# A change to a kernel

A Trainium2 kernel in raw Bass. Each change is traced through the code before it is run; then its result is given, and at the end why.

## The inputs

From the reference program:

~~~python
D_MODEL = 2048
BATCH = 1
SEQ = 256
DEPTH = 1
MIX_WIDTH = D_MODEL
POOL_WIDTH = MIX_WIDTH // 2
POOL_WINDOWS = (2, 4, 8, 16)
POOL_GROUP = POOL_WIDTH // len(POOL_WINDOWS)
ATTN_WIDTH = MIX_WIDTH - POOL_WIDTH
HEAD_DIM = 128
N_HEADS = ATTN_WIDTH // HEAD_DIM
DILATED_PATTERNS = ((128, 1), (512, 4), (2048, 16))
MAX_WINDOW = max(w for w, _ in DILATED_PATTERNS)
Q_BLOCK = 128
IN_WIDTH = POOL_WIDTH + 3 * ATTN_WIDTH
D_FF = 4 * D_MODEL
NORM_EPS = 1e-6
N_BRANCH = 4
BRANCH_WIDTH = 512
EPS = 1e-6
N_MOD = 6
DA_HEADS = 4
DA_QK_DIM = 64
DA_V_DIM = 128
N_BUCKETS = 32
MAX_DISTANCE = 128
ML_HEADS = 4
ML_DIM = 128
ML_CONV = 4
GLA_HEADS = 4
GLA_DK = 64
GLA_DV = 128
GLA_RANK = 16
GLA_TAU = 16.0
CHUNK = 64
S5_CH = 16
S5_GROUPS = BRANCH_WIDTH // S5_CH
S5_STATE = 64
FFN_HIDDEN = -(-(8 * D_MODEL) // (3 * 256)) * 256
DA_QK_W = DA_HEADS * 2 * DA_QK_DIM
DA_V_W = DA_HEADS * DA_V_DIM
ML_W = ML_HEADS * ML_DIM
GLA_K_W = GLA_HEADS * GLA_DK
GLA_V_W = GLA_HEADS * GLA_DV
def setup_inputs(seed=0):
    out = dict(first_inputs(seed))
    for name, value in second_inputs(seed + 1).items():
        if name != "x":
            out[name + "_2"] = value
    return out
def setup_inputs(seed=0):
    import zlib
    import numpy as np
    out = dict(_drawn_inputs(seed))
    spreads = {}
    factors = {'ada_b_2': 3.315,
     'norm_g_2': 7.569,
     'gla_ba_2': 6.012,
     's5_a_re_2': 64.0,
     's5_a_im_2': 64.0,
     's5_log_dt_2': 64.0,
     's5_b_re_2': 64.0,
     's5_b_im_2': 64.0,
     's5_c_re_2': 64.0,
     's5_c_im_2': 64.0,
     's5_glu_b_2': 64.0,
     'b_gate_2': 36.443,
     'rel_bias_2': 7.784}
    for name, (base, spread) in spreads.items():
        noise = np.random.default_rng([zlib.crc32(name.encode()), seed]).standard_normal(out[name].shape)
        drawn = base * np.exp(spread * noise) if base else spread * noise
        out[name] = __import__('jax').numpy.asarray(drawn.astype(out[name].dtype))
    for name, factor in factors.items():
        out[name] = (out[name] * factor).astype(out[name].dtype)
    return out
~~~

## The kernel

This version passes the check below. Parts that the changes do not touch are left out, as marked.

~~~python
from contextlib import ExitStack
import numpy as np
import concourse.bass as bass
from concourse import mybir
F32 = mybir.dt.float32
F32R = mybir.dt.float32r
ALU = mybir.AluOpType
ACT = mybir.ActivationFunctionType
AX_X = mybir.AxisListType.X
P = 128
S = 256
D = 2048
KT = D // P
TT = S // P
EPS = 1e-6
NEG = -1e30
UK = 2
COLS = 512
FT = COLS // P
RAW = 4
LEAD = 4
# ... lines 22 to 27 left out
R_IN, R_OUT, R_MLP, R_IN2, R_GATE, R_OUT2, R_FFN = 0, 8, 12, 44, 56, 76, 80
# ... lines 29 to 33 left out
POOL_WINDOWS = (2, 4, 8, 16)
POOL_PAD = max(POOL_WINDOWS)
# ... lines 36 to 38 left out
IN_ORDER = (2, 4, 6, 3, 5, 1, 0, 7)
POOL_ORDER = (2, 3, 0, 1)
SCORES_AT = (25, 28, 31, 34, 41, 44, 47, 50)
TURN_LATER = 4
BR_HEADS = 4
DA_DIM = 64
DA_SCALE = float(DA_DIM) ** -0.5
N_BUCKETS, MAX_DISTANCE = 32, 128
# ... lines 47 to 60 left out
N_SMALL = 7
# ... lines 62 to 77 left out
SMALL_K = KT // SMALL_UNITS
# ... lines 79 to 95 left out
CONST = {}
# ... lines 97 to 116 left out
VEC_COLS = (len(VEC_GROUPS) - 1) * P + VEC_ROWS[-1]
# ... lines 118 to 144 left out
    for at, col, n in ((0, COL_GATES, BR_HEADS), (32, COL_GATES + BR_HEADS, BR_HEADS), (64, COL_GLA_A, GLA_RANK)):
# ... lines 146 to 149 left out
    cols = [w[:, in2_col(c):in2_col(c) + COLS].reshape(UA // 2, WIDE_K, P, 2, WIDE_COLS).transpose(3, 0, 2, 1, 4) for c in WIDE]
    return np.stack(cols).reshape(len(WIDE), UA, P, UK, COLS)
def shape_constants():
# ... lines 153 to 155 left out
    for qt, (at, keys) in enumerate(((0, P), (P, S))):
# ... lines 157 to 160 left out
        c["count"][:, at:at + keys] = n
        c["dist"][:, at:at + keys] = np.where(n > 0, -d, NEG)
    j, t = np.arange(P)[:, None], np.arange(P)[None, :]
    for i, level in enumerate(GLA_LEVELS):
# ... lines 165 to 171 stand in the diff
    for h in range(BR_HEADS):
        c["rowsel"][h, h * P:(h + 1) * P] = 1.0
    n = S - 1 - np.arange(384)
    exact = N_BUCKETS // 2
    large = exact + (np.log(np.maximum(n, 1) / exact) / np.log(MAX_DISTANCE / exact) * (N_BUCKETS - exact)).astype(int)
    bucket = np.where(n < exact, n, np.minimum(large, N_BUCKETS - 1))
    for i in range(384):
        if n[i] >= 0:
            c["rowsel"][64 + bucket[i], i] = 1.0
# ... lines 181 to 195 stand in the diff
    ctx = ExitStack()
    def sb(name, shape, dt=F32):
        return ctx.enter_context(nc.sbuf_tensor(name, shape, dt))
    sem = {n: ctx.enter_context(nc.semaphore(n)) for n in SEMS}
    x_in = [ctx.enter_context(nc.semaphore(f"x_in{i}")) for i in range(4)]
    raw_landed = [ctx.enter_context(nc.semaphore(f"raw_landed{i}")) for i in range(RAW)]
    ada_landed = [ctx.enter_context(nc.semaphore(f"ada_landed{i}")) for i in range(ADA_RING)]
    drained = [sem["drained0"], sem["drained1"]]
    const = sb("const", [P, CONST_COLS])
    vecs = sb("vecs", [P, VEC_COLS])
    x = sb("x", [P, KT, S])
    hop = sb("hop_part", [P, KT, 2, S], F32R)
    hop_hi, hop_lo = hop[:, :, 0], hop[:, :, 1]
    hid_hi = sb("hid_hi_part", [P, 2, FT, S], F32R)
    hid_lo = sb("hid_lo_part", [P, 2, FT, S], F32R)
    w_raw = sb("w_raw", [P, RAW, UK, COLS])
    w_hi = sb("w_hi", [P, LEAD, UK, COLS], F32R)
# ... lines 213 to 215 left out
    ones = sb("ones", [P, P])
    var, std, rstd = (sb(n, [P, S]) for n in ("var", "std", "rstd"))
    cs = sb("cs", [P, KT])
# ... lines 219 to 222 left out
    gain_rows = arena[:, 71, 0:P]
    sums = sb("token_sums", [P, 6, TT, 4])
    tok_var, tok_guess, tok_inv = (sb(n, [P, 6 * TT]) for n in ("tok_var", "tok_guess", "tok_inv"))
# ... lines 226 to 228 left out
    lam_s = sb("lam_s", [P, 8])
    bias_all = sb("bias_table", [P, BR_HEADS])
    BROWS = slice(64, 64 + N_BUCKETS + 1)
    bias_table = bias_all[BROWS, :]
# ... lines 233 to 236 left out
    BT = sb("BT", [P, TT, BR_HEADS])
    s5c = [sb(n, [P, 16, S5_CH]) for n in ("s5c_re", "s5c_im")]
    s5pow = [sb(n, [P, 8, 16]) for n in ("s5pow_re", "s5pow_im")]
    s5v = sb("s5v", [P, 16, 16])
# ... lines 241 to 247 stand in the diff
        at, w = CONST[name]
        return const[0:rows, at + lo:at + (w if n is None else lo + n)]
    def vec(name, i=0, n=1):
        g, r, k = VEC[name]
        return vecs[:, g * P + r + i:g * P + r + i + n]
    def T(t, n=None):
        return arena[:, t, :] if n is None else arena[:, t:t + n, :]
# ... lines 255 to 281 left out
    def span(t, off, n):
        return arena[:, :, :].rearrange("p a b -> p (a b)")[:, t * S + off:t * S + off + n]
# ... lines 284 to 304 left out
    w_in, w_out, w_up, w_down = (units(a[n][0]) for n in ("w_in", "w_out", "w_up", "w_down"))
# ... lines 306 to 309 left out
    NORM_TILES, NORM_DST = {1: 8, 2: 8}, {1: 0, 2: 8}
    NORM_SQ, NORM_T = {1: 16, 2: 32}, {1: 0, 2: 8}
# ... lines 312 to 315 left out
    NORM_BANK = PS[4][:, 0:S]
    block = ctx.enter_context(nc.Block())
    @block.sync
    def _(sp):
        def load_x(i):
            k0, k1 = X_PIECES[i]
            sp.dma_start(T(XT + k0, k1 - k0), x_by_dim[:, k0:k1]).then_inc(x_in[i], 16)
        def load_tokens(c):
            sp.dma_start(x_tok[:, :, part(c)],
                         a["x"][0][:, part(c)].rearrange("(t p) d -> p t d", p=P)).then_inc(sem["tokens_in"], 16)
        def load(R, j, src, cond=True):
            if cond:
                sp.wait_ge(sem["lo_ready"], R * 8 + (j - RAW + 1))
            sp.dma_start(w_raw[:, j % RAW], src).then_inc(raw_landed[j % RAW], 16)
        def load_gate_rows(g):
            sp.wait_ge(sem["gate_bias"], g + 1)
            row = a["b_gate_2"][0][g // 4:g // 4 + 1, part(g % 4)]
            for at in (0, 32):
                sp.dma_start(gate_raw[at:at + 1, :], row).then_inc(sem["gate_rows_in"], 16)
        def ada(slots, j, g, col):
            for i, u in enumerate(slots):
                if u + ADA_AHEAD == j:
                    k = i % KT
                    more = (g if isinstance(g, int) else 1) + i // KT > 0 or k >= ADA_RING
                    if more:
                        sp.wait_ge(sem["ada_used"], (g + i // KT) * KT + (k - ADA_RING + 1))
                    sp.dma_start(span(ADA_SLOTS, (k % ADA_RING) * ADA_COLS, ADA_COLS),
                                 ada_w[k, :, col(i // KT)]).then_inc(ada_landed[k % ADA_RING], 16)
# ... lines 344 to 354 stand in the diff
                    continue
                ada(ADA_FIRST, 4 * UA * g + j, G_IN, ada_cols(G_IN))
                c = IN_ORDER[4 * g + j // UA]
                load(R_IN + 4 * g, j, w_in[j % UA, :, :, c * COLS:(c + 1) * COLS])
                if g == 0 and 5 <= j < 9:
                    load_tokens(j - 5)
                if (g, j) == (0, 9):
                    sp.dma_start(const[:], consts).then_inc(sem["const_in"], 16)
# ... lines 363 to 390 left out
            sp.wait_ge(sem["lo_ready"], in2_before(3, q))
# ... lines 392 to 402 left out
                    sp.wait_ge(sem["lo_ready"], in2_before(c, q))
# ... lines 404 to 442 left out
        for t in range(TT):
            for c in range(4):
                sp.wait_ge(sem["res_ready"], 4 + 4 * t + c + 1)
                sp.dma_start(out[0, t * P:(t + 1) * P, part(c)], LAST_TOK[:, t, part(c)]).then_inc(sem["stored"], 16)
        sp.wait_ge(sem["stored"], 16 * 8)
    @block.tensor
    def _(pe):
        def mm(o, w, r, start=True, stop=True):
            return nc.tensor.matmul(o, w, r, start=start, stop=stop, skip_group_check=True)
        def unit(R, j, s, hi, lo, k0, first, last, ftiles=FT):
            pe.wait_ge(sem["lo_ready"], R * 8 + (j + 1))
            slot = j % LEAD
            for f in range(ftiles):
                o = SETS[s][f // 2][:, (f % 2) * S:(f % 2 + 1) * S]
                cols = slice(f * P, (f + 1) * P)
                for k in range(UK):
                    mm(o, w_hi[:, slot, k, cols], hi[:, k0 + k], start=first and k == 0 and f % 2 == 0, stop=False)
                    mm(o, w_hi[:, slot, k, cols], lo[:, k0 + k], start=False, stop=False)
                    m = mm(o, w_lo[:, slot, k, cols], hi[:, k0 + k], start=False, stop=last and k == UK - 1)
            m.then_inc(sem["unit_done"], 1)
# ... lines 463 to 475 stand in the diff
                for k in range(UK):
                    m = mm(o, w_lo[:, slot, k, cols], hop_hi[:, UK * j + k], start=False, stop=last and k == UK - 1)
            m.then_inc(sem["unit_done"], 1)
        def token_unit(R, j, s, hi, lo, k0, first, last):
            pe.wait_ge(sem["lo_ready"], R * 8 + (j + 1))
# ... lines 481 to 487 left out
            m.then_inc(sem["unit_done"], 1)
        def token_half(j, s, t, hi, lo, k0, first, last, keep=0):
# ... lines 490 to 512 left out
        def wide_chunk(c, between):
            for q in range(UA):
# ... lines 515 to 517 left out
                pe.wait_ge(sem["lo_ready"], in2_done(c, q))
                wh, wl = (flat(w[:, q % LEAD]).rearrange("p (k n) -> p k n", k=WIDE_K) for w in (w_hi, w_lo))
                for f in range(2):
                    o = SETS[i % 2][f]
                    cols = slice(f * P, (f + 1) * P)
                    for k in range(WIDE_K):
                        mm(o[:], wh[:, k, cols], flat(hop[:, k0 + k]), start=k0 + k == 0, stop=False)
# ... lines 525 to 536 stand in the diff
        def turn_chunk(n, c, src, banks):
            for f in range(FT):
                for t in range(TT):
                    m = nc.tensor.transpose(PS[banks[f // 2]][:, ((f % 2) * TT + t) * P:((f % 2) * TT + t + 1) * P],
                                            src[:, t, c * COLS + f * P:c * COLS + (f + 1) * P], ident)
            m.then_inc(sem["x_turned"], 1)
        def turn_hidden(src, m, sig, count):
            pe.wait_ge(sig, count)
# ... lines 545 to 570 left out
        def pool_product(groups, banks):
            pool_w = T(32, 8)
            pe.wait_ge(sem["pool_w_in"], 16)
            for g, bank in zip(groups, banks):
                pe.wait_ge(sem["pooled"], POOL_ORDER.index(g) + 1)
# ... lines 576 to 579 left out
                m.then_inc(sem["pool_psum"], 1)
        def first_mixer(u):
            if u == 14:
# ... lines 583 to 596 stand in the diff
                        pe.wait_ge(sem["bias_copied"], 1)
                    for p in ((0, 1, 2) if h == 0 else (3, 4) if h == 4 else ()):
                        stored(p)
# ... lines 600 to 612 left out
            if u == 57:
# ... lines 614 to 617 left out
                pool_product(POOL_ORDER[0:2], (4, 5))
            if u == 59:
                pe.wait_ge(sem["mod_ready"], G_IN + 1)
# ... lines 621 to 627 stand in the diff
            early_unit(q, 0, q == UA - 1)
            first_mixer(q)
        for p in range(1, 8):
            (token_chunk if IN_ORDER[p] >= 6 else chunk)(R_IN, UA * p, H_IN + p // 2, p % 2, between=first_mixer)
        def last_heads(u):
            if u in (1, 2):
                i = u - 1
                if i == 0:
                    stored(7)
                for h in range(2):
# ... lines 638 to 645 stand in the diff
                    if c == 0:
                        pe.wait_ge(sem["a_out"], HEADS // 2 + 2)
                    else:
                        pe.wait_ge(sem["xT_ready"], TURNED[3] + c)
# ... lines 650 to 664 left out
        def last_rows(q):
            if q == 3:
                pe.wait_ge(drained[1], H_MLP + 1)
                pe.wait_ge(sem["xT_ready"], TURNED[3] + 3)
# ... lines 669 to 692 left out
                    pe.wait_ge(sem["xT_ready"], KEPT[n] + b + 1)
# ... lines 694 to 696 left out
                m.then_inc(sem["x_turned"], 1)
        def turn_rest(n, c, src):
            pe.wait_ge(sem["rows_ready"], ROW_SETS[n] + c + 1)
            pe.wait_ge(sem["xT_ready"], KEPT[n] + STAGGER + 2 * (c - 1))
# ... lines 701 to 708 left out
                        pe.wait_ge(sem["lo_ready"], R * 8 + (q + 1))
                    elif q in (1, 3):
                        turn_rest(n, 2 + q // 2, src)
                    pe.wait_ge(sem["hop_ready"], HOP[n] + STAGGER * t + q + 1)
                    m = token_half(q, 0, t, hop_hi, hop_lo, UK * q, q == 0, False, keep=HELD[n])
                    if t == 1:
                        m.then_inc(sem["unit_done"], 1)
            for q in range(STAGGER, UA):
                pe.wait_ge(sem["hop_ready"], HOP[n] + UK * (q + 1))
# ... lines 718 to 731 left out
                        pe.wait_ge(sem["lo_ready"], R * 8 + (j0 + q + 1))
# ... lines 733 to 736 left out
                        m.then_inc(sem["unit_done"], 1)
                    elif k == UB - 1:
                        m.then_inc(sem["half_done"], 1)
# ... lines 740 to 744 left out
            nc.tensor.transpose(PS[bank][:, 0:P], gains[:], ident).then_inc(sem["gain_turned"], 1)
        def gain_steps(u):
            if u == 12:
                pe.wait_ge(sem["gain_ready"], 1)
                pe.wait_ge(sem["xT_ready"], KEPT[5] + 2 * STAGGER + 4)
# ... lines 750 to 754 left out
        for q in range(SMALL_UNITS):
            pe.wait_ge(sem["lo_ready"], in2_done(3, q))
            o, hi, lo = SETS[1][0][:, 0:S], small(w_hi, q), small(w_lo, q)
            for k in range(SMALL_K):
                at = SMALL_K * q + k
# ... lines 760 to 762 left out
            m.then_inc(sem["unit_done"], 2)
# ... lines 764 to 773 left out
                        pe.wait_ge(sem["gain_rows"], 1)
# ... lines 775 to 828 left out
                    mm(PS[4][:, 0:S], C("rowsel", BR_HEADS, h * P, P), T(40)[0:BR_HEADS, :]).then_inc(sem["m_bc"], 1)
# ... lines 830 to 879 left out
                m.then_inc(sem["g_out_psum"], 1)
# ... lines 881 to 889 left out
                pe.wait_ge(sem["s_bu"], 2 * t + part)
# ... lines 891 to 894 left out
            m.then_inc(sem["s_bu_psum"], 1)
# ... lines 896 to 902 left out
            pe.wait_ge(sem["s_x"], 2 * t + part + 1)
# ... lines 904 to 979 left out
            pe.wait_ge(sem["lo_ready"], R_OUT2 * 8 + (3 * UA + q + 1))
            m = token_half(3 * UA + q, 1, 0, hop_hi, hop_lo, UK * q, False, q == UA - 1)
        m.then_inc(sem["half_done"], 1)
        for q in range(UA - STAGGER, UA):
            m = token_half(3 * UA + q, 1, 1, hop_hi, hop_lo, UK * q, False, q == UA - 1)
            m.then_inc(sem["unit_done"], 1)
# ... lines 986 to 995 left out
        def ffn_step(R, H, at, par, m, between=None):
# ... lines 997 to 1010 left out
                pe.wait_ge(sem["gain_ready"], 2)
# ... lines 1012 to 1021 left out
    def _(act):
        def copy(o, i, scale=1.0):
            return nc.scalar.activation(o, i, ACT.Copy, scale=scale)
        def split(R, j, first=False, cols=COLS):
            act.wait_ge(raw_landed[j % RAW], (R * (8 // RAW) + j // RAW) * 16 + 16)
            if not first:
                act.wait_ge(sem["unit_done"], R * 8 + (j - LEAD + 1))
            copy(w_hi[:, j % LEAD, :, 0:cols], w_raw[:, j % RAW, :, 0:cols]).then_inc(sem["hi_ready"], 1)
        def held_split(R, j):
            act.wait_ge(raw_landed[j % RAW], (R * (8 // RAW) + j // RAW) * 16 + 16)
            copy(held(hid_hi, j), w_raw[:, j % RAW]).then_inc(sem["hi_ready"], 1)
# ... lines 1033 to 1038 left out
        def squares(n, g, src):
            nc.scalar.activation(T(NORM_SQ[n] + 4 * g, 4), T(src + 4 * g, 4), ACT.Square).then_inc(sem["sq_ready"], 1)
# ... lines 1041 to 1045 left out
            act.wait_ge(sem["tok_var"], k)
            cols = slice(TT * i, TT * (i + n))
            inverse_root(tok_guess[:, cols], tok_var[:, cols]).then_inc(sem["tok_guess"], 1)
        def evict_turned(n, c, banks, scale, bias=None):
            act.wait_ge(sem["x_turned"], TURNED[n] + c + 1)
# ... lines 1051 to 1057 left out
            m.then_inc(sem["xT_ready"], 1)
        chained = [0]
        def then(ins):
            chained[0] += 1
            ins.then_inc(sem["act_chain"], 1)
            act.wait_ge(sem["act_chain"], chained[0])
        def inverse_root(o, v):
            return nc.scalar.activation(o, v, ACT.Abs_reciprocal_sqrt)
        def norm(n):
            guess(n)
            for k in range(NORM_TILES[n]):
                act.wait_ge(sem["normed"], NORMED[n] + k + 1)
                copy(hop_hi[:, NORM_DST[n] + k], T(NORM_T[n] + k)).then_inc(sem["hop_hi"], 1)
        def hi_pair(n, b):
            act.wait_ge(sem["xT_ready"], TURNED[n] + b // 2 + 1)
            copy(hop_hi[:, 2 * b:2 * b + 2], T(XT + 2 * b, 2)).then_inc(sem["hop_hi"], 2)
        def guess(n):
            act.wait_ge(sem["var_ready"], n)
            inverse_root(std[:], var[:]).then_inc(sem["std_ready"], 1)
        DT, MAG, THR, SIN, HALF = 0, 1, 2, 3, 4
        act.wait_ge(sem["cleared"], 1)
        copy(tok_guess[:, 0:1], ones[:, 0:1])
        act.wait_ge(sem["vec_in"], 16)
        for b in range(KT // 2):
            for i, (k0, _) in enumerate(X_PIECES):
                if k0 == 2 * b:
                    act.wait_ge(x_in[i], 16)
# ... lines 1085 to 1094 stand in the diff
                    act.wait_ge(sem["tokens_in"], 64)
                m = token_square(SUM_X, u - 7, x_tok, (0, 4, 12, 38)[u - 7])
                if u == 10:
                    m.then_inc(sem["tok_sums"], 1)
# ... lines 1099 to 1112 stand in the diff
                nc.scalar.activation(s5v[:, SIN], s5v[:, THR], ACT.Sin)
                nc.scalar.activation(s5v[:, HALF], s5v[:, THR], ACT.Sin, scale=0.5).then_inc(sem["s_sin"], 1)
            for h in range(HEADS):
# ... lines 1116 to 1122 left out
                if u == SCORES_AT[h] + TURN_LATER:
# ... lines 1124 to 1126 left out
                    copy(span(49, CW * (h % 4), CW), PS[6][:, 0:CW]).then_inc(sem["a_probsT"], 1)
                if h < HEADS // 2 and u == SCORES_AT[h] + TURN_LATER + 1:
                    act.wait_ge(sem["a_out_psum"], h + 1)
                    copy(T(8 + h), PS[7][:, 0:S]).then_inc(sem["a_out"], 1)
            for i, first in enumerate((0, 2)):
                if u == (57, 59)[i]:
                    for g, bank in zip(POOL_ORDER[first:first + 2], ((4, 5), (6, 7))[i]):
                        act.wait_ge(sem["pool_psum"], POOL_ORDER.index(g) + 1)
                        for f in range(2):
# ... lines 1136 to 1145 stand in the diff
            if j == 61:
                norm(1)
        for j in range(4 * UA):
# ... lines 1149 to 1152 left out
            if j in (1, 2):
                act.wait_ge(sem["a_out_psum"], HEADS // 2 + j)
                copy(T(10 + 2 * j, 2), halves(PS[(7, 5)[j - 1]][:])).then_inc(sem["a_out"], 1)
# ... lines 1156 to 1167 left out
            if 0 <= b < 6:
                act.wait_ge(sem["unit_done"], R_OUT * 8 + 3 * UA + b + 1)
# ... lines 1170 to 1187 left out
                token_square(SUM_MLP, 3, x_tok, 40).then_inc(sem["tok_sums"], 1)
# ... lines 1189 to 1207 left out
            act.wait_ge(sem["s_spilled"], 16 * S5_TILES)
# ... lines 1209 to 1220 left out
            act.wait_ge(sem["tok_var"], k)
            cols = slice(TT * SUM_MID + t, TT * SUM_Y + t + 1, TT)
            inverse_root(tok_guess[:, cols], tok_var[:, cols]).then_inc(sem["tok_guess"], 1)
        def hi_half(n, t, b):
            cols = slice(t * P, (t + 1) * P)
            act.wait_ge(sem["xT_ready"], KEPT[n] + STAGGER * t + b + 1)
            copy(hop_hi[:, 2 * b:2 * b + 2, cols], T(XT + 2 * b, 2)[:, :, cols]).then_inc(sem["hop_hi"], 1)
        def act_rest_pair(n, c, gain, shift):
            act.wait_ge(sem["x_turned"], TURNED[n] + 2 * STAGGER + c - 1)
            act.wait_ge(sem["xT_ready"], KEPT[n] + 2 * STAGGER + 2 * (c - 2))
# ... lines 1231 to 1234 left out
            m.then_inc(sem["xT_ready"], 1)
        def hi_rest(n, b):
            act.wait_ge(sem["xT_ready"], KEPT[n] + 2 * STAGGER + b - 4 + 1)
            copy(hop_hi[:, 2 * b:2 * b + 2], T(XT + 2 * b, 2)).then_inc(sem["hop_hi"], 2)
# ... lines 1239 to 1246 left out
        def act_turned_half(n, t, b, gain, shift):
            act.wait_ge(sem["x_turned"], TURNED[n] + STAGGER * t + b + 1)
            act.wait_ge(sem["xT_ready"], KEPT[n] + STAGGER * t + b)
            for k in range(2 * b, 2 * b + 2):
                m = nc.scalar.activation(T(XT + k)[:, t * P:(t + 1) * P], PS[4 + b][:, (k % 2) * P:(k % 2 + 1) * P], ACT.Identity,
                                         scale=gain[:, k:k + 1], bias=mod[:, shift * KT + k:shift * KT + k + 1])
            m.then_inc(sem["xT_ready"], 1)
# ... lines 1254 to 1259 left out
        half_square(3, 0, 8).then_inc(sem["tok_sums"], 1)
# ... lines 1261 to 1269 left out
        half_square(3, 1, 28).then_inc(sem["tok_sums"], 1)
# ... lines 1271 to 1277 left out
        def projection_unit(c, q):
            ahead = in2_ahead(c, q)
            slot = ahead[1] % LEAD
            at = UA * ahead[0] + ahead[1] + (UA - LEAD if ahead[0] == 3 else 0)
            act.wait_ge(raw_landed[slot], (R_IN2 * (8 // RAW) + at // RAW) * 16 + 16)
            act.wait_ge(sem["unit_done"], in2_before(*ahead))
            if ahead[0] == 3:
                copy(small(w_hi, slot), small(w_raw, slot)).then_inc(sem["hi_ready"], 2)
            else:
                copy(w_hi[:, slot], w_raw[:, slot]).then_inc(sem["hi_ready"], 1)
# ... lines 1288 to 1291 left out
            act.wait_ge(sem["unit_done"], in2_done(c, q))
# ... lines 1293 to 1305 left out
                    act.wait_ge(sem["gain_turned"], 1)
                    copy(gain_rows[32:32 + KT, :], PS[4][32:32 + KT, 0:P]).then_inc(sem["gain_rows"], 1)
# ... lines 1308 to 1397 left out
                nc.scalar.activation(T(36, 4), T(36, 4), ACT.Silu).then_inc(sem["g_sig"], 1)
# ... lines 1399 to 1405 left out
                act.wait_ge(sem["g_out_psum"], 1)
                for b in range(2):
                    m = copy(T(2 * b, 2), halves(PS[6 + b][:]), scale=GLA_SCALE)
                m.then_inc(sem["g_out"], 1)
                act.wait_ge(sem["g_out"], 1)
# ... lines 1411 to 1416 left out
            act.wait_ge(sem["s_bu_psum"], 2 * t + part + 1)
            if t:
                if part:
                    act.wait_ge(sem["s_x"], 2 * t)
                else:
                    act.wait_ge(sem["s_first"], t)
            for b in range(2):
                m = copy(BU[part][:, 2 * b:2 * b + 2], halves(PS[4 + b][:]))
            m.then_inc(sem["s_bu"], 1)
# ... lines 1426 to 1478 left out
                    act.wait_ge(sem["unit_done"], (R_GATE + 15) * 8 + 30 + b + 1)
# ... lines 1480 to 1486 left out
            act.wait_ge(sem["tok_var"], k)
            inverse_root(tok_guess[:, col:col + n], tok_var[:, col:col + n]).then_inc(sem["tok_guess"], 1)
# ... lines 1489 to 1498 left out
                m.then_inc(sem["mix_read"], 1)
# ... lines 1500 to 1502 left out
        act.wait_ge(sem["half_done"], 3)
        mix_square(3, 0, span(67, 0, COLS)).then_inc(sem["mix_read"], 1)
# ... lines 1505 to 1580 left out
    def _(dve):
        V = nc.vector
        steps = [0]
        def then(ins):
            steps[0] += 1
            ins.then_inc(sem["dve_chain"], 1)
            dve.wait_ge(sem["dve_chain"], steps[0])
# ... lines 1588 to 1616 left out
        def norm(n, src, gain, midway=None):
# ... lines 1618 to 1622 left out
            for i in range(tiles + lag):
                if midway is not None and i == 4:
                    midway()
                if i < tiles:
                    stt(T(NORM_T[n] + i), src(i), gain(i), rstd[:], ALU.mult, ALU.mult).then_inc(sem["normed"], 1)
                k = i - lag
                if k >= 0:
                    dve.wait_ge(sem["hop_hi"], HOP[n] + k + 1)
                    V.tensor_tensor(hop_lo[:, dst + k], T(NORM_T[n] + k), hop_hi[:, dst + k].bitcast(F32),
                                    ALU.subtract).then_inc(sem["hop_ready"], 1)
        def lo_pair(n, b):
            dve.wait_ge(sem["hop_hi"], HOP[n] + 2 * (b + 1))
            V.tensor_tensor(hop_lo[:, 2 * b:2 * b + 2], T(XT + 2 * b, 2), hop_hi[:, 2 * b:2 * b + 2].bitcast(F32),
                            ALU.subtract).then_inc(sem["hop_ready"], 2)
# ... lines 1637 to 1644 left out
        dve.sem_inc(drained[0], 1)
        dve.sem_inc(drained[1], 1)
        dve.sem_inc(sem["cleared"], 1)
        def by_token(ap, tiles):
            return ap.unsqueeze(1).to_broadcast([P, tiles, S])
        for b in range(KT // 2):
            dve.wait_ge(sem["hop_hi"], 2 * (b + 1))
            for k in range(2 * b, 2 * b + 2):
                m = stt(hop_lo[:, k], T(XT + k), vec("norm_mix_g", k), hop_hi[:, k].bitcast(F32), ALU.mult, ALU.subtract)
# ... lines 1654 to 1669 stand in the diff
        def ada(slots, j, g):
            for i, u in enumerate(slots):
                if u == j:
# ... lines 1673 to 1694 left out
        def first_mixer(u):
            for h in range(HEADS):
                s, stat = span(46, CW * (h % 2), CW), st[:, h % 2]
                if u == SCORES_AT[h]:
# ... lines 1699 to 1702 left out
                    stt(s, C("dist"), slope / A_SCALE, PS[4][:, 0:CW], ALU.mult, ALU.add).then_inc(sem["a_masked"], 1)
# ... lines 1704 to 1718 left out
        def scaled_chunk(p):
            dve.wait_ge(sem["unit_done"], R_IN * 8 + UA * (p + 1))
            if IN_ORDER[p] >= 6:
                for t in range(TT):
                    m = V.tensor_scalar(T(4 * IN_ORDER[p], 4)[:, :, t * P:(t + 1) * P],
                                        SETS[p % 2][t][:].rearrange("p (h d) -> p h d", h=4), inverse(SUM_X, t), None, ALU.mult)
                m.then_inc(drained[p % 2], 1)
                return
            for b in range(2):
                m = V.tensor_tensor(T(4 * IN_ORDER[p] + 2 * b, 2), halves(SETS[p % 2][b][:]), by_token(inv0, 2), ALU.mult)
            m.then_inc(drained[p % 2], 1)
        DT, MAG, THR, SIN, HALF, COS, RE, IM, DEN, FRE, FIM, T0, T1, K = range(14)
        are, aim = vec("s5_a_re_2", 0, 16), vec("s5_a_im_2", 0, 16)
# ... lines 1732 to 1738 stand in the diff
            then(V.tensor_scalar(v(K), v(K), -ROUND, None, ALU.add))
            for part in TWO_PI:
                then(stt(v(THR), v(K), -part, v(THR), ALU.mult, ALU.add))
            V.tensor_scalar(v(THR), v(THR), -PI_BELOW, PI_BELOW, ALU.max, ALU.min).then_inc(sem["s_trig"], 1)
        def s5_discrete():
            dve.wait_ge(sem["s_sin"], 1)
# ... lines 1745 to 1781 left out
        coefficients = {18: s5_angle, 24: s5_discrete, 35: s5_factor, 37: s5_outputs,
                        38: lambda: s5_powers(range(3)), 39: lambda: s5_powers(range(3, 6)),
# ... lines 1784 to 1789 stand in the diff
            if j == 40:
                dve.sem_inc(sem["s_pow"], 1)
            if j == 11:
                token_variance(1, SUM_X, sem["tok_sums"], 1)
            if j == 12:
                token_inverse(1, SUM_X)
                dve.wait_ge(sem["const_in"], 16)
                for t in range(TT):
                    m = V.tensor_scalar(span(46, t * P, P), ident, inverse(SUM_X, t), None, ALU.mult)
# ... lines 1799 to 1810 stand in the diff
                scaled_chunk(j // UA)
            ada(ADA_FIRST, j, G_IN)
# ... lines 1813 to 2430 left out
        dve.wait_ge(sem["tok_sums"], 8)
        row_variance(cols[1], SUM_FFN, 1, 4).then_inc(sem["tok_var"], 1)
# ... lines 2433 to 2437 left out
    def _(pool):
        G = nc.gpsimd
        steps = [0]
        def then(ins):
            steps[0] += 1
            ins.then_inc(sem["pool_chain"], 1)
            pool.wait_ge(sem["pool_chain"], steps[0])
        def small(o, i):
            pool.dma_start(o, i).then_inc(sem["small_in"], 16)
        pool.wait_ge(sem["cleared"], 1)
        pool.wait_ge(sem["lo_ready"], 12)
# ... lines 2449 to 2453 left out
        at = 0
        for o in s5c:
            small(flat(o[:]), s5_in[:, at:at + 256])
# ... lines 2457 to 2469 stand in the diff
            w = POOL_WINDOWS[g]
            p = IN_ORDER.index(g // 2)
# ... lines 2472 to 2477 left out
            while lag < w:
                src, dst = bufs[cur], bufs[1 - cur]
                then(G.tensor_tensor(dst[:, :, pad:], src[:, :, pad:], src[:, :, pad - lag:pad + S - lag], ALU.add))
# ... lines 2481 to 2494 stand in the diff
            n = 1 << l
            c1, s1 = (s5pow[i][:, l, 4 * t:4 * t + 4].unsqueeze(2).to_broadcast([P, 4, n]) for i in range(2))
# ... lines 2497 to 2505 left out
        pool.wait_ge(sem["hop_ready"], HOP[5])
        pool.wait_ge(sem["s_pow"], 1)
        for t in range(S5_TILES):
            pool.wait_ge(sem["hid_ready"], 3 * t + 1)
            if t:
                pool.wait_ge(sem["s_spilled"], 16 * t)
# ... lines 2512 to 2521 left out
            table_level(t, 7)
            pool.dma_start(s5_scratch[t], flat(T(16, 12))).then_inc(sem["s_spilled"], 16)
# ... lines 2524 to 2530 stand in the diff
        def gain_out(i):
            pool.wait_ge(sem["gain_rows"], i + 1)
            pool.dma_start(gain_scratch[i].rearrange("(k p) -> k p", p=P),
                           gain_rows[32 + 32 * i:32 + 32 * i + KT, :]).then_inc(sem["scratch_out"], 16)
            pool.wait_ge(sem["scratch_out"], 16 * i + 32)
# ... lines 2536 to 2550 left out
        pool.sem_inc(sem["m_conv"], 1)
# ... lines 2552 to 2609 left out
~~~

## The check

Each version is built for the chip and then run in the instruction-level simulator with its race detector on. The run must end, and the outputs must be finite and agree with the reference within bounds. A version can fail by a data race, a semaphore race, a deadlock, NaN or inf, wrong values, a read of memory that it has not written, or a refusal by the build. The simulator fills memory that was never written with NaN and refuses most reads of bytes that still belong to an earlier tile.

## Change 1, to the kernel above

~~~diff
--- before.py
+++ after.py
@@ -165,7 +165,7 @@
         c["levels"][:, i * P:(i + 1) * P] = ((t // level) % 2 == 1) & (j // level == t // level - 1)
     c["causal"][:] = np.where(j >= t, 0.0, NEG)
     for g, w in enumerate(POOL_WINDOWS):
-        c["poolfix"][:, g * POOL_PAD:(g + 1) * POOL_PAD] = 1.0 / np.minimum(np.arange(POOL_PAD) + 1, w)
+        c["poolfix"][:, g * POOL_PAD:(g + 1) * POOL_PAD] = w / np.minimum(np.arange(POOL_PAD) + 1, w)
     for ii in range(4):
         for g in range(8):
             c["s5c"][:, ii * 8 + g] = (g == 2 * ii + np.arange(P) // S5_STATE)
@@ -181,15 +181,15 @@
         else:
             c["rowsel"][64 + N_BUCKETS, i] = NEG
     return np.concatenate([c[n] for n in CONST], axis=1)
-SEMS = """const_in gain_turned gain_ready vec_in tokens_in small_in x_turned cs_ready lam_sums lam_exps
-bias_rows_ready bias_psum bias_copied bias_in hi_ready lo_ready unit_done drained0 drained1 sq_ready sum_ready
-var_ready std_ready normed hop_hi hop_ready tok_sums tok_var tok_guess half_done inv_psum xT_ready gain_rows wide_in mix_read
+SEMS = """first_in first_hi const_in gain_turned gain_ready vec_in tokens_in small_in x_turned cs_ready lam_sums exps_ready
+bias_copied bias_in hi_ready lo_ready unit_done drained0 drained1 sq_ready sq_summed sum_ready
+var_ready std_ready normed hop_hi hop_ready tok_sums tok_var tok_guess half_done early_psum xT_ready gain_rows wide_in mix_read
 pool_w_in pooled pool_psum pool_ready a_scores a_masked a_negmax a_exp a_probs a_probsT_psum a_probsT
 a_out_psum a_out hid_sq hid_turned hid_hi hid_ready ada_used mod_psum mod_summed mod_ready gates_ready d_scores
 d_masked d_negmax d_exp d_probs d_probsT_psum d_probsT d_out_psum d_out branch_ready hn_sq hn_sum
 hn_var hn_std m_conv m_silu m_absz m_log m_rows m_bc m_BT m_qk m_A m_E m_S m_ST_psum m_ST m_out_psum
 m_out m_sig g_z_psum g_z g_absz g_log g_arg g_exp g_qk g_att_psum g_att_read g_att g_x_copied
-g_out_psum g_out g_sig s_dt s_trig s_sin s_pow s_spilled s_in0 s_in1 s_c0 s_c1 s_bu_psum s_bu s_first s_x
+g_out_psum g_out g_sig s_trig s_sin s_pow s_spilled s_in0 s_in1 s_c0 s_c1 s_bu_psum s_bu s_first s_x
 s_y_psum s_y s_z s_glu_psum s_glu glu_in x_normed x_parked x_back op_hi sig_free merged_hi merged_ready res_ready stored
 wide_lo gate_rows_in gate_bias_hi gate_bias merged_turned merged_kept half_added half_gained act_chain dve_chain pool_chain scratch_out rows_ready inverse_ready cleared""".split()
 def two_blocks(nc, a, consts, columns, x_by_dim, s5_in, s5_blocks, small_in, wide_in2, out):
@@ -241,7 +241,7 @@
     gain_scratch = nc.dram_tensor("gain_scratch", [2, D], F32, kind="Internal")
     x_scratch = nc.dram_tensor("x_scratch", [P, KT, S], F32, kind="Internal")
     s5_scratch = nc.dram_tensor("s5_scratch", [S5_TILES, P, 3 * 4 * S], F32, kind="Internal")
-    bias_scratch = nc.dram_tensor("bias_scratch", [BR_HEADS, P, 384], F32, kind="Internal")
+    bias_scratch = nc.dram_tensor("bias_scratch", [BR_HEADS, 384], F32, kind="Internal")
     PS = [ctx.enter_context(nc.psum_tensor(f"ps{i}", [P, 512], F32)) for i in range(8)]
     SETS = [(PS[0], PS[1]), (PS[2], PS[3])]
     def C(name, rows=P, lo=0, n=None):
@@ -344,11 +344,16 @@
         def ada_cols(g):
             return lambda i: slice((g + i) * ADA_COLS, (g + i + 1) * ADA_COLS)
         load_x(0)
-        sp.dma_start(vecs[:], columns).then_inc(sem["vec_in"], 16)
-        for q in range(RAW):
-            load(0, q, w_in[q, :, :, IN_ORDER[0] * COLS:(IN_ORDER[0] + 1) * COLS], cond=False)
+        sp.dma_start(vecs[:, 0:KT], columns[:, 0:KT]).then_inc(sem["vec_in"], 16)
+        first = slice(IN_ORDER[0] * COLS, (IN_ORDER[0] + 1) * COLS)
+        sp.dma_start(w_raw[:, 0, 0], w_in[0, :, 0, first]).then_inc(sem["first_in"], 16)
+        sp.dma_start(w_raw[:, 0, 1], w_in[0, :, 1, first]).then_inc(raw_landed[0], 16)
+        load_x(1)
+        for q in range(1, RAW):
+            load(0, q, w_in[q, :, :, first], cond=False)
             if q < 3:
                 load_x(q + 1)
+        sp.dma_start(vecs[:, KT:], columns[:, KT:]).then_inc(sem["vec_in"], 16)
         for g in range(2):
             for j in range(4 * UA):
                 if g == 0 and j < RAW:
@@ -463,13 +468,18 @@
         def early_unit(j, s, last):
             def place(f):
                 return SETS[s][f // 2][:, (f % 2) * S:(f % 2 + 1) * S], slice(f * P, (f + 1) * P)
-            pe.wait_ge(sem["hi_ready"], R_IN * 8 + (j + 1))
             slot = j % LEAD
-            for f in range(FT):
-                o, cols = place(f)
-                for k in range(UK):
+            def high(k):
+                for f in range(FT):
+                    o, cols = place(f)
                     mm(o, w_hi[:, slot, k, cols], hop_hi[:, UK * j + k], start=j == 0 and k == 0 and f % 2 == 0, stop=False)
                     mm(o, w_hi[:, slot, k, cols], hop_lo[:, UK * j + k], start=False, stop=False)
+            if j == 0:
+                pe.wait_ge(sem["first_hi"], 1)
+                high(0)
+            pe.wait_ge(sem["hi_ready"], R_IN * 8 + (j + 1))
+            for k in range(1 if j == 0 else 0, UK):
+                high(k)
             pe.wait_ge(sem["lo_ready"], R_IN * 8 + (j + 1))
             for f in range(FT):
                 o, cols = place(f)
@@ -525,12 +535,10 @@
                         m = mm(o[:, 0:S], wl[:, k, cols], hop_hi[:, k0 + k], start=False, stop=k0 + k == KT - 1)
                 m.then_inc(sem["unit_done"], 1)
                 between(UA * c + q)
-        def norm_sum(n, groups):
-            sq = T(NORM_SQ[n], NORM_TILES[n])
-            for g in groups:
-                pe.wait_ge(sem["sq_ready"], 2 * (n - 1) + g + 1)
-                for k in range(4 * g, 4 * g + 4):
-                    m = mm(NORM_BANK, ones[:], sq[:, k], start=k == 0, stop=k == NORM_TILES[n] - 1)
+        def norm_sum(n):
+            pe.wait_ge(sem["sq_summed"], n)
+            for k in range(2):
+                m = mm(NORM_BANK, ones[:], T(NORM_SQ[n] + k), start=k == 0, stop=k == 1)
             m.then_inc(sem["sum_ready"], 1)
         def normed(n):
             return lambda q: pe.wait_ge(sem["hop_ready"], (HOP[1] if n == 2 else HOP[n]) + UK * (q + 1))
@@ -583,14 +591,12 @@
                 pe.wait_ge(sem["inverse_ready"], 1)
                 for t in range(TT):
                     m = mm(PS[4][:, t * P:(t + 1) * P], ones[:], span(46, t * P, P))
-                m.then_inc(sem["inv_psum"], 1)
+                m.then_inc(sem["early_psum"], 1)
             if u == 17:
                 pe.wait_ge(drained[0], H_IN + 2)
                 pe.wait_ge(sem["const_in"], 16)
-                pe.wait_ge(sem["bias_rows_ready"], 1)
-                for h in range(BR_HEADS):
-                    m = mm(PS[4 + h][:, 0:384], span(50, h * P, P)[BROWS, :], C("rowsel", n=384)[BROWS, :])
-                m.then_inc(sem["bias_psum"], 1)
+                pe.wait_ge(sem["small_in"], 16 * N_SMALL)
+                mm(PS[4][0:BR_HEADS, 0:384], bias_table, C("rowsel", n=384)[BROWS, :]).then_inc(sem["early_psum"], 1)
             for h in range(HEADS):
                 if u == SCORES_AT[h]:
                     if h == 0:
@@ -621,7 +627,7 @@
                 pool_product(POOL_ORDER[2:4], (6, 7))
             if u == 61:
                 pe.wait_ge(sem["pool_ready"], 4)
-                norm_sum(1, range(2))
+                norm_sum(1)
         pe.wait_ge(drained[0], H_IN + 1)
         for q in range(UA):
             normed(0)(q)
@@ -638,8 +644,8 @@
                     g = 2 * i + h
                     m = weighted_values(PS[(7, 5)[i]][:, h * S:(h + 1) * S], T(28 + g), span(49, CW * g, CW))
                 m.then_inc(sem["a_out_psum"], 1)
-            if u == 3:
-                norm_sum(2, range(2))
+            if u == 4:
+                norm_sum(2)
             for c in range(3):
                 if u == OUT_LAST[c] + 2:
                     pe.wait_ge(drained[c % 2], H_OUT + c // 2 + 2)
@@ -1085,10 +1091,17 @@
             for k in range(2 * b, 2 * b + 2):
                 m = copy(hop_hi[:, k], T(XT + k), scale=vec("norm_mix_g", k))
             m.then_inc(sem["hop_hi"], 2)
-            if b < LEAD:
+            if b == 0:
+                act.wait_ge(sem["first_in"], 16)
+                copy(w_hi[:, 0, 0], w_raw[:, 0, 0]).then_inc(sem["first_hi"], 1)
+                act.wait_ge(raw_landed[0], 16)
+                act.wait_ge(sem["first_hi"], 1)
+                copy(w_hi[:, 0, 1], w_raw[:, 0, 1]).then_inc(sem["hi_ready"], 1)
+            elif b < LEAD:
                 split(0, b, first=True)
         def first_mixer(u):
             if u == 4:
+                act.wait_ge(sem["vec_in"], 32)
                 nc.scalar.activation(cs[:], vec("c_2", 0, KT), ACT.Silu).then_inc(sem["cs_ready"], 1)
             if 7 <= u < 11:
                 if u == 7:
@@ -1099,14 +1112,12 @@
             if u == 12:
                 token_guess(1, SUM_X)
             if u == 17:
-                act.wait_ge(sem["bias_psum"], 1)
-                for h in range(BR_HEADS):
-                    m = copy(span(32, h * 384, 384), PS[4 + h][:, 0:384])
-                m.then_inc(sem["bias_copied"], 1)
+                act.wait_ge(sem["early_psum"], 2)
+                copy(span(32, 0, 384)[0:BR_HEADS, :], PS[4][0:BR_HEADS, 0:384]).then_inc(sem["bias_copied"], 1)
             if u == 15:
                 act.wait_ge(sem["lam_sums"], 1)
-                nc.scalar.activation(lam_s[:, 2:4], lam_s[:, 0:2], ACT.Exp).then_inc(sem["lam_exps"], 1)
-                nc.scalar.activation(s5v[:, DT], s5v[:, 15], ACT.Exp).then_inc(sem["s_dt"], 1)
+                nc.scalar.activation(lam_s[:, 2:4], lam_s[:, 0:2], ACT.Exp)
+                nc.scalar.activation(s5v[:, DT], s5v[:, 15], ACT.Exp).then_inc(sem["exps_ready"], 1)
             if u == 21:
                 act.wait_ge(sem["s_trig"], 1)
                 nc.scalar.activation(s5v[:, MAG], s5v[:, MAG], ACT.Exp)
@@ -1136,10 +1147,12 @@
                             m = nc.scalar.activation(T(2 * g + f), PS[bank][:, f * S:(f + 1) * S], ACT.Copy,
                                                      scale=vec("pool_scale", 2 * g + f))
                         m.then_inc(sem["pool_ready"], 1)
+            if u == 58:
+                act.wait_ge(sem["pool_ready"], 2)
+                squares(1, 1, 0)
             if u == 60:
                 act.wait_ge(sem["pool_ready"], 4)
-                for g in range(2):
-                    squares(1, g, 0)
+                squares(1, 0, 0)
         for j in range(8 * UA):
             split(R_IN, j + LEAD)
             first_mixer(j)
@@ -1654,16 +1667,12 @@
             m.then_inc(sem["hop_ready"], 2)
             if b < LEAD:
                 split(0, b)
-        def bias_rows():
+        def lambda_sums():
             dve.wait_ge(sem["small_in"], 16 * N_SMALL)
-            for h in range(BR_HEADS):
-                m = V.tensor_scalar(span(50, h * P, P)[BROWS, :], ones[BROWS, :],
-                                    bias_table[:, h:h + 1], None, ALU.mult)
-            m.then_inc(sem["bias_rows_ready"], 1)
             then(V.tensor_tensor(lam_prod, lam[:, 0::2, :], lam[:, 1::2, :], ALU.mult))
             V.reduce_sum(lam_s[:, 0:2], lam_prod, axis=AX_X).then_inc(sem["lam_sums"], 1)
         def negative_lambda():
-            dve.wait_ge(sem["lam_exps"], 1)
+            dve.wait_ge(sem["exps_ready"], 1)
             then(V.tensor_tensor(lam_s[:, 4:5], lam_s[:, 3:4], lam_s[:, 2:3], ALU.subtract))
             then(V.tensor_scalar(lam_s[:, 5:6], lam_s[:, 4:5], -LAM_INIT, None, ALU.add))
         neg_lam = lam_s[:, 5:6]
@@ -1732,7 +1741,7 @@
         def v(i):
             return s5v[:, i]
         def s5_angle():
-            dve.wait_ge(sem["s_dt"], 1)
+            dve.wait_ge(sem["exps_ready"], 1)
             then(V.tensor_tensor(v(MAG), v(DT), are, ALU.mult))
             then(V.tensor_tensor(v(THR), v(DT), aim, ALU.mult))
             then(V.tensor_scalar(v(K), v(THR), float(1 / (2 * np.pi)), ROUND, ALU.mult, ALU.add))
@@ -1784,6 +1793,10 @@
                         40: lambda: s5_powers(range(6, 8))}
         inv0 = T(45)
         for j in range(8 * UA):
+            if j == 14:
+                dve.wait_ge(sem["early_psum"], 1)
+                then(V.tensor_copy(inv0, PS[4][:, 0:S]))
+                scaled_chunk(0)
             split(R_IN, j + LEAD)
             if j in coefficients:
                 coefficients[j]()
@@ -1799,12 +1812,8 @@
                 m.then_inc(sem["inverse_ready"], 1)
             if j == 8:
                 dve.wait_ge(sem["cs_ready"], 1)
-            if j == 14:
-                dve.wait_ge(sem["inv_psum"], 1)
-                then(V.tensor_copy(inv0, PS[4][:, 0:S]))
-                scaled_chunk(0)
             if j == 15:
-                bias_rows()
+                lambda_sums()
             if j == 17:
                 negative_lambda()
             if j % UA == UA - 1 and 0 < j // UA < 7:
@@ -2457,13 +2466,11 @@
             at += 256
         small(s5v[:, 15, :], s5_in[:, at:at + 16])
         pool.wait_ge(sem["bias_copied"], 1)
-        pool.dma_start(bias_scratch[:].rearrange("h p j -> p h j"),
-                       span(32, 0, BR_HEADS * 384).rearrange("p (h j) -> p h j", h=BR_HEADS)).then_inc(sem["scratch_out"], 16)
+        pool.dma_start(bias_scratch[:], span(32, 0, 384)[0:BR_HEADS, :]).then_inc(sem["scratch_out"], 16)
         pool.wait_ge(sem["scratch_out"], 16)
         pool.dma_start(T(32, 8), a["pool_w"][0].rearrange("g (c p) f -> p (g c) f", p=P)).then_inc(sem["pool_w_in"], 16)
         pad = POOL_PAD
         bufs = [span(40, 2 * (pad + S) * i, 2 * (pad + S)).rearrange("p (a b) -> p a b", a=2) for i in range(2)]
-        head = span(55, 0, 2 * pad).rearrange("p (a b) -> p a b", a=2)
         for b in bufs:
             then(G.memset(b, 0.0))
         for g in POOL_ORDER:
@@ -2481,14 +2488,25 @@
                 cur, lag = 1 - cur, 2 * lag
             tail = bufs[cur]
             scale = C("poolfix", lo=g * pad, n=pad).unsqueeze(1).to_broadcast([P, 2, pad])
-            then(G.tensor_tensor(head, tail[:, :, pad:2 * pad], scale, ALU.mult))
-            then(G.tensor_tensor(head, head, u[:, :, 0:pad], ALU.subtract))
+            then(G.tensor_tensor(tail[:, :, pad:2 * pad], tail[:, :, pad:2 * pad], scale, ALU.mult))
             then(G.tensor_scalar(tail[:, :, pad:], tail[:, :, pad:], 1.0 / w, None, ALU.mult))
-            then(G.tensor_tensor(u, tail[:, :, pad:], u, ALU.subtract))
-            then(G.tensor_copy(u[:, :, 0:pad], head))
-            pool.sem_inc(sem["pooled"], 1)
+            G.tensor_tensor(u, tail[:, :, pad:], u, ALU.subtract).then_inc(sem["pooled"], 1)
+            pool.wait_ge(sem["pooled"], POOL_ORDER.index(g) + 1)
+        def square_pair(n, count, g):
+            pool.wait_ge(sem["sq_ready"], count)
+            o, i = T(NORM_SQ[n] + 4 * g, 2), T(NORM_SQ[n] + 4 * g + 2, 2)
+            then(G.tensor_tensor(o, o, i, ALU.add))
+        def square_sum(n):
+            o, i = T(NORM_SQ[n], 2), T(NORM_SQ[n] + 4, 2)
+            G.tensor_tensor(o, o, i, ALU.add).then_inc(sem["sq_summed"], 1)
+        square_pair(1, 1, 1)
+        square_pair(1, 2, 0)
+        square_sum(1)
+        square_pair(2, 3, 0)
         pool.wait_ge(sem["a_out_psum"], HEADS // 2 + 2)
         pool.dma_start(wide, a["norm_final_g"].partition_broadcast(P)).then_inc(sem["wide_in"], 16)
+        square_pair(2, 4, 1)
+        square_sum(2)
         mask = C("s5c").rearrange("p (i g) -> p i g", i=4).unsqueeze(3).to_broadcast([P, 4, 8, S5_CH])
         cosT, sinT = T(16, 4), T(20, 4)
         def table_level(t, l):
@@ -2524,7 +2542,7 @@
         pool.wait_ge(sem["hop_ready"], HOP[7])
         pool.wait_ge(sem["x_normed"], 4)
         tensor = bias_scratch
-        at = [[383, P], [P * 384, BR_HEADS]]
+        at = [[-1, P], [384, BR_HEADS]]
         bias = span(28, 0, BR_HEADS * CW).rearrange("p (h j) -> p h j", h=BR_HEADS)
         pool.dma_start(bias[:, :, 0:P], bass.AP(tensor, P - 1 + P, at + [[1, P]])).then_inc(sem["bias_in"], 16)
         pool.dma_start(bias[:, :, P:CW], bass.AP(tensor, P - 1, at + [[1, S]])).then_inc(sem["bias_in"], 16)
~~~

### Trace

1. Hunks in order.
- `poolfix` becomes `w / min(...)`.
- SEMS removes lam_exps, bias_rows_ready, bias_psum, inv_psum and s_dt. It adds first_in, first_hi, exps_ready, sq_summed and early_psum, so the count is unchanged.
- `bias_scratch` shrinks to [4, 384].
- SP splits the `vecs` load in two, both on `vec_in`, and splits weight unit 0 over `first_in` and `raw_landed[0]`.
- PE `early_unit` runs k outermost. `norm_sum` reads two tiles after `sq_summed`.
- PE u==14 and u==17 share `early_psum`, and the bias product becomes one matmul into PS[4][0:4, 0:384]. `norm_sum(2)` moves from u 3 to u 4.
- ACT splits unit 0, waits `vec_in` 32 at u 4, makes one bias copy, shares `exps_ready`, and squares group 1 at u 58.
- DVE drops the bias rows and moves the j==14 block ahead of `split`.
- Pool reworks the head fix, adds the square sums, and uses a bias read with step -1.

2. Is an x piece loaded twice or lost? `load_x(0)` and `load_x(1)` are explicit, then q=1 gives piece 2 and q=2 gives piece 3. Each piece is loaded once on its own `x_in[i]`.

3. Weight unit 0. Half 0 increments `first_in` and half 1 increments `raw_landed[0]`. ACT waits 16 on each, copies half 0 (`first_hi` 1), waits `first_hi`, then copies half 1 (`hi_ready` 1). DVE's lo split therefore sees both halves landed and copied. The count of `raw_landed[0]` after unit 0 is 16, as `split` expects for later units.

4. PSUM flags in `early_unit`, j=0. For k=0, f=0 starts bank 0, f=1 writes the other columns without start onto cleared bits, and f=2 starts bank 1. k=1 then has start False everywhere and accumulates. At j=1 and j=7 no start is given. The sums are intact.

5. `vec_in`. SP issues `dma_start(vecs[:, 0:KT], ...).then_inc(sem["vec_in"], 16)`, then two half-unit loads, three x pieces and three weight units. It then issues `dma_start(vecs[:, KT:], ...).then_inc(sem["vec_in"], 16)`. Does any SP wait stand between the two? `load(..., cond=False)` skips its wait and `load_x` has none. Both DMAs can be in flight together.

6. ACT's first reader does `act.wait_ge(sem["vec_in"], 16)` and then copies with `scale=vec("norm_mix_g", k)`. Can the second DMA help meet 16? The Trainium skill's DMA page says completion on an issuing queue is not FIFO. It says each participating engine posts its own +1, and that two in-flight DMAs on one semaphore let a wait pass before the first has fully landed. For example, 12 increments from the first and 4 from the second make 16. No line forces ACT to pass its wait before the second is issued: ACT also waits `cleared`, and SP never waits for ACT here. The later wait of 32 equals the total and is sound; the wait of 16 is not. This is a real finding.

7. Does other printed code share a DMA semaphore this way? `tokens_in` is waited at 64, its total; `small_in` at 16 * 7, its total; `scratch_out` is waited before the next issue; x pieces and raw slots have their own semaphores. Nothing printed removes the mixing for `vec_in`.

8. Do columns 0:16 hold `norm_mix_g`? The VEC table is left out, so this stays open. Later vector reads: `c_2` follows the 32 wait, and DVE's `s5_a_re_2` at j 18 follows `exps_ready` from ACT u 15, after u 4.

9. `early_psum`. PE makes it 1 at u 14 and 2 at u 17, and both come from matmuls, which complete in order. DVE waits 1 and ACT waits 2. The u 17 overwrite of PS[4] waits `drained[0]` at H_IN + 2, which `scaled_chunk(0)` raises after the `then` copy of PS[4]. Ordered.

10. Moved DVE block: j=14 waits for PE u 14, which needs unit 14's lo, made at j=10, and `inverse_ready` from j=12. No cycle.

11. Bias product: lhsT is `bias_all[64:97]`, [33, 4], and the moving operand is [33, 384]; the output has 4 partitions and 1536 bytes, within a bank. PE waits for all of `small_in`. The earlier row build multiplied the same table by ones, so values match. PS[5..7] are no longer written there.

12. Bias read: the old index 383p + 49152h + off + j lands in row p at off - p + j. The new one is off - p + 384h + j. The minimum is 127 - 127 = 0. The maximum is 255 + 1152 + 127 = 1534, and also 127 + 1152 + 255 = 1534, below 1536. The Trainium skill does not say a DRAM source may not step backwards.

13. `exps_ready`: two ACT activations with the increment on the second. The ACT queue is strict FIFO, and the increment is attached to the engine instruction that finishes last. DVE waits 1 before both uses.

14. Pool head: sum * w / min(t+1, w), then * 1/w, minus u, gives the former result. Each step is chained. `pooled` is now on the last subtract and counts 1 to 4 in POOL_ORDER.

15. Square sums, n=1. ACT u 58 needs `pool_ready` 2, already given at u 57 for groups 2 and 3 (T4..T7), and writes T20..T23. Did PE still need those keys? Head 7 scores are at u 50, and ACT consumes its probabilities at u 54. Pool adds T22..23 into T20..21, T18..19 into T16..17, then T20..21 into T16..17. PE sums two tiles, covering all eight. Counts 1, 2 match the order.

16. n=2: Pool waits 3, issues `wide` after `a_out_psum` 6, then waits 4. PE raised 6 at u 2, before blocking at u 4. The ACT squares for n=2 and the unit order behind OUT_LAST are left out, so whether a unit before u 4's sum needs norm 2 cannot be settled.

17. Weighing. The certain defect in printed lines is the `vec_in` wait of 16, which either load's increments can help meet. It stands at the very start, ahead of every other risk. The negative DRAM step and unseen out-projection order are weaker doubts. The forecast is a semaphore race at ACT's first `vec_in` wait.

Verdict before the run: it fails with a semaphore race (chance of passing: 33 in 100).

### Result

The version was refused by the build.

~~~text
ValueError: I-18267: neuron-cc cannot compile the DMA traced at kernel.py:2547. Its source access pattern on bias_scratch is [[-1, 128], [384, 4], [1, 128]] ([step, count] in elements, after Bass reshaped it to match the other side), starting at element 255. Dim 0 has a step of -1, and only a later dim may step backwards through DRAM. Issue one DMA for each step of dim 0, or copy in forward order and reorder afterwards (a matmul with a flipped identity reverses the partitions of finite values).
  line 2626, in kernel: r = run_bass_kernel_spmd(nc, [arrays], core_ids=[0])
~~~

## Trying a fix

The message names the source of the bias read at start 255: 128 rows, one per partition, step -1. The next read, from 127, has the same slip. Both take their outer dims from `at = [[-1, P], [384, BR_HEADS]]`, which the change wrote after shrinking `bias_scratch` to one row per head. Step 12 checked only the bounds. Partition p needs column off - p + j. With 128 copies of each row the flat index is 384p + off - p + j, so the step is +383. The repair must supply those copies: the DMA can write them from the four computed rows by a repeated source, keeping the single product and small copy. Reversing the rows instead would make the last dim step backwards, element by element. Step 6's separate `vec_in` fault also stands; a wait for 16 before the second load cures it.

~~~diff
--- before.py
+++ after.py
@@ -242,5 +242,5 @@
     x_scratch = nc.dram_tensor("x_scratch", [P, KT, S], F32, kind="Internal")
     s5_scratch = nc.dram_tensor("s5_scratch", [S5_TILES, P, 3 * 4 * S], F32, kind="Internal")
-    bias_scratch = nc.dram_tensor("bias_scratch", [BR_HEADS, 384], F32, kind="Internal")
+    bias_scratch = nc.dram_tensor("bias_scratch", [BR_HEADS, P, 384], F32, kind="Internal")
     PS = [ctx.enter_context(nc.psum_tensor(f"ps{i}", [P, 512], F32)) for i in range(8)]
     SETS = [(PS[0], PS[1]), (PS[2], PS[3])]
@@ -354,4 +354,5 @@
             if q < 3:
                 load_x(q + 1)
+        sp.wait_ge(sem["vec_in"], 16)
         sp.dma_start(vecs[:, KT:], columns[:, KT:]).then_inc(sem["vec_in"], 16)
         for g in range(2):
@@ -2467,5 +2468,6 @@
         small(s5v[:, 15, :], s5_in[:, at:at + 16])
         pool.wait_ge(sem["bias_copied"], 1)
-        pool.dma_start(bias_scratch[:], span(32, 0, 384)[0:BR_HEADS, :]).then_inc(sem["scratch_out"], 16)
+        pool.dma_start(bias_scratch[:],
+                       span(32, 0, 384)[0:BR_HEADS, :].unsqueeze(1).to_broadcast([BR_HEADS, P, 384])).then_inc(sem["scratch_out"], 16)
         pool.wait_ge(sem["scratch_out"], 16)
         pool.dma_start(T(32, 8), a["pool_w"][0].rearrange("g (c p) f -> p (g c) f", p=P)).then_inc(sem["pool_w_in"], 16)
@@ -2543,5 +2545,5 @@
         pool.wait_ge(sem["x_normed"], 4)
         tensor = bias_scratch
-        at = [[-1, P], [384, BR_HEADS]]
+        at = [[383, P], [P * 384, BR_HEADS]]
         bias = span(28, 0, BR_HEADS * CW).rearrange("p (h j) -> p h j", h=BR_HEADS)
         pool.dma_start(bias[:, :, 0:P], bass.AP(tensor, P - 1 + P, at + [[1, P]])).then_inc(sem["bias_in"], 16)
~~~

Both bias reads now step forward by 383, and their largest index within a head is 127 * 383 + 255 + 127 = 49023, below 49152. The write still counts 16 on `scratch_out`. The SP wait depends only on the first vector load, so it closes no cycle, and it puts the later increments after the counted ones. The new risk is the zero-step SBUF source in a DMA; the left-out second norm order may hide another fault. Chance of passing: 72 in 100.

The patched version passed the check.

The run confirms that the forward step with 128 stored copies is accepted and gives right values in the simulator; the patched version was not run on a chip. The refusal is cured, at the price of the smaller scratch. The `vec_in` wait was not tested alone; it gives up the overlap of the two vector loads, which a semaphore of its own would keep. "Step 12 checked only the bounds" is false: it also weighed the backward step. "The repair must supply those copies" is too strong: the message names two other ways.

## Why change 1 failed

The build's message states the deciding rule: only a later dim of a DMA's DRAM pattern may step backwards. The address range plays no part in it. Before the change these lines were protected by `[BR_HEADS, P, 384]`: each head's row was stored 128 times, and the step of 383 = 384 - 1 moved one copy forward and one element back. The refusal comes before anything is simulated.

On a chip. The build refuses this version, so no program exists and nothing reaches a chip.

The trace in hindsight. Step 12 went wrong. It computed the range of the new read correctly, 0 to 1534, but then let the backward step pass because it knew of no rule against it. The printed code gave a strong hint: the old version stored 128 copies of each row and walked them with 383, an expense whose visible effect is to make a backward shift with a positive step. The change removed exactly that, in its one new pattern with a negative leading step.

Step 17 then ranked the semaphore fault first, although a refusal by the build comes before any simulated race. The reasoning of step 6 holds: the second load's increments are ordered neither after the wait for 16 nor after the increments that it counted. No run tested that sharing, because the failing version was never simulated and the patched version already has the wait between the two loads.

The patched version passed the check with the order of the second norm that step 16 left open.

To carry over. When a change gives a DMA a new DRAM pattern, check the sign of the step of dim 0 as well as the address range. Per the build's message, only a later dim may step backwards.
